# A change to a kernel

A Trainium2 kernel in raw Bass. Each change is traced through the code before it is run; then its result is given, and at the end why.

## The inputs

From the reference program:

~~~python
D_MODEL = 1024
BATCH = 1
SEQ = 1024
DEPTH = 2
N_HEADS = D_MODEL // 128
QK_NOPE_DIM = 64
QK_ROPE_DIM = 32
QK_HEAD_DIM = QK_NOPE_DIM + QK_ROPE_DIM
V_HEAD_DIM = 64
ATTN_WIDTH = N_HEADS * V_HEAD_DIM
Q_LORA_RANK = D_MODEL // 4
KV_LORA_RANK = D_MODEL // 4
ROPE_THETA = 10000.0
Q_BLOCK = 128
FOURIER_WIDTH = D_MODEL // 2
FOURIER_GROUP_DIM = 128
N_FOURIER_GROUPS = FOURIER_WIDTH // FOURIER_GROUP_DIM
N_BRANCHES = 2
NORM_EPS = 1e-6
IN_WIDTH = (Q_LORA_RANK + KV_LORA_RANK + QK_ROPE_DIM + ATTN_WIDTH
            + 2 * FOURIER_WIDTH + N_BRANCHES * D_MODEL)
DEPTH_2 = 1
D_MIX = D_MODEL
ATT_HEADS = 8
ATT_HEAD_DIM = 64
ATT_WIDTH = ATT_HEADS * ATT_HEAD_DIM
KV_LATENT = 128
IDX_HEADS = 8
IDX_DIM = 32
TOPK_MAX = 256
SSM_WIDTH = D_MIX - ATT_WIDTH
GROUP_CH = 16
N_GROUPS = SSM_WIDTH // GROUP_CH
STATE = 64
DT_MIN = 0.001
DT_MAX = 0.1
LN_EPS = 1e-5
RMS_EPS = 1e-6
DEEPNORM_ALPHA = (2 * DEPTH_2) ** 0.25
DEEPNORM_BETA = (8 * DEPTH_2) ** -0.25
def setup_inputs(seed=0):
    out = dict(first_inputs(seed))
    for name, value in second_inputs(seed + 1).items():
        if name != "x":
            out[name + "_2"] = value
    return out
def setup_inputs(seed=0):
    import zlib
    import numpy as np
    out = dict(_drawn_inputs(seed))
    spreads = {}
    factors = {'norm_g': 4.479,
     'q_latent_g': 8.0,
     'kv_latent_g': 8.0,
     'w_uq': 3.597,
     'w_ukv': 3.25,
     'q_head_g': 8.0,
     'k_head_g': 8.0,
     'w_attn_proj': 3.245,
     'b_merge': 8.0,
     'kv_norm_g_2': 8.0,
     'w_uk_2': 3.288,
     'w_uv_2': 2.678,
     'log_dt_2': 64.0,
     'a_re_2': 64.0,
     'a_im_2': 64.0,
     'b_re_2': 64.0,
     'b_im_2': 64.0,
     'c_re_2': 64.0,
     'c_im_2': 64.0,
     'b_glu_2': 64.0,
     'ln_b_2': 5.699}
    for name, (base, spread) in spreads.items():
        noise = np.random.default_rng([zlib.crc32(name.encode()), seed]).standard_normal(out[name].shape)
        drawn = base * np.exp(spread * noise) if base else spread * noise
        out[name] = __import__('jax').numpy.asarray(drawn.astype(out[name].dtype))
    for name, factor in factors.items():
        out[name] = (out[name] * factor).astype(out[name].dtype)
    return out
~~~

## The kernel

This version passes the check below. Parts that the changes do not touch are left out, as marked.

~~~python
from contextlib import ExitStack
import numpy as np
import concourse.bass as bass
from concourse import mybir
ALU = mybir.AluOpType
ACT = mybir.ActivationFunctionType
AX = mybir.AxisListType
F32 = mybir.dt.float32
F32R = mybir.dt.float32r
P = 128
S = 1024
D = 1024
NT = S // P
KD = D // P
L = 2
H = 8
QL = KVL = 256
NOPE, ROPE, VD = 64, 32, 64
# ... lines 19 to 29 left out
UNITS = H * NT
# ... lines 31 to 35 left out
W_SLOTS = 2
# ... lines 37 to 40 left out
IH, ID = 8, 32
TOPK = 256
CH, NG, NST = 16, 32, 64
# ... lines 44 to 46 left out
NPAIR = NG // 2
HP = NPAIR // 4
ALPHA = 2 ** 0.25
LN_EPS = 1e-5
MASKED = -3.0e38
TAKEN = -3.4e38
C2_C, C2_GA, C2_U, C2_GS = 512, 936, 1448, 1960
NIDX = C2_GA - C2_C
S5_LOADS = 4 + 2
LATE = [(3, 7)] + [(t, h) for t in (4, 5, 6) for h in (1, 3, 5, 6, 7)]
START = [("x", 0)] + [s for t in range(NT - 1) for s in (("x", t + 1), ("c", t))] + [("c", NT - 1)]
def start_banks(i):
    return (1 + 2 * i) % 8, (2 + 2 * i) % 8
def qk_steps(h):
    return [1, 2, 3, 5] if h == 1 else [NT * (h - 1) + n for n in (-1, 1, 3, 5)]
QK_TURNS = {u: (h, i) for h in range(1, H) for i, u in enumerate(qk_steps(h))}
class Banks:
    def __init__(self, full, free):
        self.full, self.free = full, free
        self.n = [1] * 8
    def count(self, b):
        return self.n[b]
    def take(self, b):
        self.n[b] += 1
        return self.n[b] - 1
# ... lines 72 to 74 left out
class Steps:
    def __init__(self, eng, sem):
        self.eng, self.sem, self.n = eng, sem, 0
# ... lines 78 to 82 left out
    def link(self, ins):
        self.done(ins)
        self.wait()
def build(nc, a, out):
    with ExitStack() as ctx:
        def sb(name, shape, dt=F32):
            return ctx.enter_context(nc.sbuf_tensor(name, shape, dt))
# ... lines 90 to 93 left out
        def sem(name):
            return ctx.enter_context(nc.semaphore(name))
        PS = ctx.enter_context(nc.psum_tensor("PS", [P, 8, 512], F32))
        hT, hHi = sb2("hT", "hHi", [P, KD, S])
        R0, uHi = sb2("R0", "uHi", [P, 8, 1024])
# ... lines 99 to 104 left out
        ident = sb("ident", [P, P])
# ... lines 106 to 125 left out
        rsum, rinv = sums[:, 0:UNITS], sums[:, UNITS:2 * UNITS]
# ... lines 127 to 138 left out
        r0 = R0[:, :, :].rearrange("p a b -> p (a b)")
# ... lines 140 to 167 left out
        r3a, r3b, r2b, hTf = flat(R3a), flat(R3b), flat(R2b), flat(hT)
        xT = hT
        sel, at = [], 0
        for t in range(NT):
            w = (t + 1) * P
            half, lo = (r2a, at) if t < 7 else (r2b, 0)
            sel.append(half[:, lo:lo + w])
            at += w
        c2 = r2b[:, 1024:2048].rearrange("p (t c) -> p t c", t=NT)
        c2T = r2b[:, 2048:3072]
# ... lines 178 to 185 left out
        UT = r0[:, 4096:8192].rearrange("p (g c) -> p g c", g=NG)
        yT = r0[:, 4096:8192].rearrange("p (k s) -> p k s", k=4)
# ... lines 188 to 193 left out
        CT = flat(u_mid).rearrange("p (i q c) -> p i q c", i=2, q=NPAIR)
        Bb = rt[:, :, :, :].rearrange("p a b c -> p (a b c)").rearrange("p (i q c) -> p i q c", i=2, q=NPAIR)
# ... lines 196 to 204 left out
        K16 = [part(r3a, 0, f)[0:CH].rearrange("p (g c) -> p g c", g=2 * HP) for f in range(2)]
        rot = [part(r3a, 0, f).rearrange("p (i q c) -> p i q c", i=2, q=HP) for f in range(2)]
        TT = [part(r3a, 2048, f).rearrange("p (g c) -> p g c", g=2 * HP) for f in range(2)]
# ... lines 208 to 211 left out
        DT = rinv[0:CH, 0:NG]
        dtmp = kro[0:CH, 0:2 * HP, 0:CH]
        vb = [r3b[:, 0:512], r3b[:, 512:1024]]
        gb = [r3b[:, 1024:1536], r3b[:, 1536:2048]]
# ... lines 216 to 233 stand in the diff
        w_in_slot = [sem(f"w_loaded{s}") for s in range(W_SLOTS)]
        w_used = [sem(f"w_used{s}") for s in range(W_SLOTS)]
        s_const = sem("constants_loaded")
        s_xin = [sem(f"x_loaded{t}") for t in range(NT)]
# ... lines 238 to 294 left out
        s2_glu = sem("glu_ready")
        s2_wk = sem("wuk_loaded")
        s2_wv = sem("wuv_loaded")
# ... lines 298 to 303 stand in the diff
        s2_od = [sem(f"out_tile_written{i}") for i in range(2)]
        s_dve = sem("dve_steps")
        s_act = sem("act_steps")
# ... lines 307 to 323 left out
        marks = {}
        block = ctx.enter_context(nc.Block())
        @block.tensor
        def _(pe):
# ... lines 328 to 330 left out
            def begin(b):
                pe.wait_ge(free[b], bk.take(b))
                return PS[:, b, :]
# ... lines 334 to 339 left out
            for l in range(L):
                pe.wait_ge(s_par, 96 * l + 96)
                b0 = begin(0)
                pe.transpose(b0[:, 0:P], rows[:, :], ident[:, :]).then_inc(full[0], 1)
# ... lines 344 to 365 left out
                for m in range(4):
                    pe.wait_ge(s_uwlo, l * 4 + m + 1)
                    for n in range(2):
# ... lines 369 to 371 left out
                        for k in range(KD):
# ... lines 373 to 375 left out
                            if m == n == k == 0:
                                mm.then_inc(w_used[0], 1)
# ... lines 378 to 382 left out
                for t in range(NT):
                    pe.wait_ge(s_cn, l * NT + t + 1)
                    o = begin(t % 8)
                    for k in range(4):
                        mm = pe.transpose(o[:, k * P:(k + 1) * P], c_tok[:, t, k * P:(k + 1) * P], ident[:, :])
                        if t == k == 0:
                            mm.then_inc(w_used[1], 1)
# ... lines 390 to 408 left out
                for j in range(NT):
                    o = begin(j % 8)
                    e, s0 = j // 4, (j % 4) * P
                    for g in range(FG):
# ... lines 413 to 415 left out
                        if j == g == 0:
                            mm.then_inc(w_used[0], 1)
# ... lines 418 to 442 left out
                def qk_turn(h, i):
                    pe.wait_ge(s_stage, l * 2 * H + 2 * h + i // 2 + 1)
                    o = begin(7)
                    for j in range(4):
                        t = 4 * (i % 2) + j
                        mm = pe.transpose(o[0:QK, j * P:(j + 1) * P], stage[:, i // 2, t, :], ident[:, :])
                        if h == i == j == 0:
                            mm.then_inc(w_used[1], 1)
# ... lines 451 to 502 left out
                pe.transpose(o[:, 0:P], sums[:, :], ident[:, :]).then_inc(full[0], 1)
# ... lines 504 to 548 left out
                for i in range(2 * KD):
# ... lines 550 to 553 left out
                    for t in range(NT):
# ... lines 555 to 557 left out
                        if t == k == 0:
                            mm.then_inc(w_used[(13 + n) % W_SLOTS], 1)
# ... lines 560 to 566 left out
                pe.nop().then_inc(w_used[1], 1)
# ... lines 568 to 587 left out
            pe.transpose(o[:, P:P + KD], rows[0:KD, :], ident[0:KD, 0:KD]).then_inc(full[0], 1)
# ... lines 589 to 618 left out
            def gates(i, last, tiles=range(4)):
                wz = k_of(weights2(i))
                for m in tiles:
                    for n in range(2):
                        b = 2 * m + n
                        o = begin(b)
                        for k in range(KD):
                            mm = pe.matmul(o, wz[:, k, m * P:(m + 1) * P], xT[:, k, n * 512:(n + 1) * 512],
                                           start=(k == 0), stop=(k == 7))
                            if m == n == k == 0 and last is not None:
                                mm.then_inc(w_used[last], 1)
                        mm.then_inc(full[b], 1)
            m1_free = {}
            def s5_kernel(f):
# ... lines 633 to 643 left out
                for k in range(HP):
                    qq = f * HP + k
                    for lo, hi in ((0, CH), (CH, P)):
                        for j, (ct, ca) in enumerate(((CT[:, 0, qq, :], ca_re[p]), (CT[:, 1, qq, :], ca_ni[p]))):
                            for i in range(2):
                                r_ = slice(NST * i, NST * i + NST)
# ... lines 650 to 667 left out
            def s5_outputs(f):
# ... lines 669 to 677 left out
                for k in range(HP):
                    for j, ca in enumerate((ca_re[p], ca_ni[p])):
                        for i in range(2):
                            r_ = slice(NST * i, NST * i + NST)
# ... lines 682 to 688 left out
            for v in range((NT - 2) * IH):
# ... lines 690 to 693 left out
                for n in range((w + 511) // 512):
# ... lines 695 to 697 left out
                    if n == 0 and w > 512 and v == 2 * IH:
                        mm.then_inc(w_used[0], 1)
# ... lines 700 to 719 left out
            for b in range(8):
                o = begin(b)
                for k in range(4):
                    g = 4 * b + k
                    mm = pe.transpose(o[:, k * P:(k + 1) * P], r0[:, g * P:(g + 1) * P], ident[:, :])
                    if b == k == 0:
                        mm.then_inc(w_used[1], 1)
# ... lines 727 to 743 left out
            for i in range(CL):
                o = begin(i)
                for k in range(4):
                    mm = pe.transpose(o[:, k * P:(k + 1) * P], Y[:, i, k * P:(k + 1) * P], ident[:, :])
                    if i == k == 0:
                        mm.then_inc(w_used[1], 1)
# ... lines 750 to 752 left out
            for m in range(4):
                for n in range(2):
                    for br in range(2):
                        b = (4 * m + 2 * n + br) % 8
                        o = begin(b)
                        for k in range(4):
                            mm = pe.matmul(o, wg[:, k, (4 * br + m) * P:(4 * br + m + 1) * P],
                                           yT[:, k, n * 512:(n + 1) * 512], start=(k == 0), stop=(k == 3))
# ... lines 761 to 796 stand in the diff
                pe.wait_ge(free[2 * (u % 2)], bk.count(2 * (u % 2)))
                for j in range(2):
                    if 4 * j > t:
                        continue
                    o = begin(4 + j)
                    for c in range(4 * j, min(4 * j + 4, t + 1)):
# ... lines 803 to 865 stand in the diff
            sp.dma_start(dft_d[:, :], a["c_dft_d"]).then_inc(s_const, 16)
            sp.dma_start(cosT[:, :, :], a["c_cos"].rearrange("(t p) c -> p t c", p=P)).then_inc(s_const, 16)
            sp.dma_start(sinT[:, :, :], a["c_sin"].rearrange("(t p) c -> p t c", p=P)).then_inc(s_const, 16)
            def parameters(l):
                for dst, name, n in [(0, "norm_g", KD), (KD, "q_latent_g", 2), (KD + 2, "kv_latent_g", 2)]:
                    sp.dma_start(rows[dst:dst + n, :], a[name][l].rearrange("(k p) -> k p", p=P)).then_inc(s_par, 16)
                sp.dma_start(rows[KD + 4:N_ROWS, :],
                             a["b_merge"][l].rearrange("b (k p) -> (b k) p", p=P)).then_inc(s_par, 16)
                sp.dma_start(gq[:, :], a["q_head_g"][l].partition_broadcast(P)).then_inc(s_par, 16)
                sp.dma_start(gk[:, :], a["k_head_g"][l].partition_broadcast(P)).then_inc(s_par, 16)
            def chunk(l, i):
# ... lines 877 to 881 left out
                sp.wait_ge(w_used[s], takes)
                slot = W[:, s, 0:4096]
                k512 = slot.rearrange("p (k c) -> p k c", k=8)
                def load(dst, src):
                    sp.dma_start(dst, src).then_inc(w_in_slot[s], 16)
# ... lines 887 to 917 left out
            sp.wait_ge(s_init, 3)
            parameters(0)
            for l in range(L):
                chunk(l, 0)
                chunk(l, 1)
                for t in range(NT):
                    sp.wait_ge(s_xin[t], 16)
                sp.wait_ge(s_xnew, l + 1)
                sp.dma_start(xres.rearrange("(t p) d -> p t d", p=P), x1[:, :, :]).then_inc(s_xsave, 16)
                for i in range(2, 5):
                    chunk(l, i)
                sp.wait_ge(s_o, l + 1)
                chunk(l, 5)
                sp.wait_ge(s_rsT, l + 1)
                sp.dma_start(rsums.rearrange("h (t p) -> (h t) p", p=P), rsT).then_inc(s_rsw, 16)
                sp.wait_ge(s_rsw, 16 * l + 16)
                for h in range(H):
                    r_ = slice(VD * (h % 2), VD * (h % 2) + VD)
                    sp.dma_start(sums_bc[r_, h // 2, :], rsums[h].partition_broadcast(VD)).then_inc(s_bc, 16)
# ... lines 937 to 940 left out
                sp.wait_ge(s_xsave, l * 16 + 16)
                sp.dma_start(x1[:, :, :], xres.rearrange("(t p) d -> p t d", p=P)).then_inc(s_xback, 16)
            sp.wait_ge(s_xnew, L + 1)
            def small(dst, src, q):
                sp.dma_start(dst, src).then_inc(q, 16)
            def load2(i, srcs):
                sl = i % W_SLOTS
                sp.wait_ge(w_used[sl], 1 + L * W_TAKES[sl] + i // W_SLOTS)
                for dst, src in srcs(W[:, sl, 0:4096]):
                    sp.dma_start(dst, src).then_inc(w_in_slot[sl], 16)
# ... lines 951 to 969 left out
            for i, n in enumerate(["c_re_2", "c_im_2"]):
                for hh in range(2):
                    small(craw[:, 4 * i:4 * i + 4, hh * NST:(hh + 1) * NST],
                          a[n][0].rearrange("g c p -> (g c) p").rearrange("(k r) p -> r k p", r=P), s2_par)
            for i, n in enumerate(["b_re_2", "b_im_2"]):
                small(Braw[:, i], a[n][0].rearrange("(q h) p c -> (h p) q c", h=2), s2_par)
            load2(1, cols(C2_U, SW))
            small(xres.rearrange("(t p) d -> p t d", p=P), x1[:, :, :], s_xsave)
            load2(2, cols(C2_GA, AW))
            for f in range(4):
                if f == 2:
                    load2(3, cols(C2_GS, SW))
                if f >= 2:
                    sp.wait_ge(full[7], marks["y", f - 2])
                sp.wait_ge(s2_K, f + 1)
                for j in range(CL):
                    sp.dma_start(TT[f % 2][j * CH:(j + 1) * CH, :, j * CH:P], K16[f % 2][:, :, 0:(CL - j) * CH]
                                 ).then_inc(s2_TT[f % 2], 16)
            load2(4, lambda slot: [(slot.rearrange("p (k c) -> p k c", k=4),
                                    a["w_glu_2"][0].rearrange("(k p) c -> p k c", p=P))])
# ... lines 990 to 1010 stand in the diff
                sp.wait_ge(s2_od[i], 16 * (NT // 2))
        @block.scalar
        def _(act):
# ... lines 1014 to 1018 left out
            def arrive(b):
                act.wait_ge(full[b], bk.take(b) + 1)
                return PS[:, b, :]
            for l in range(L):
                def x_std(t):
                    act.wait_ge(s_xin[t], 16)
                    act.wait_ge(free[t], x_done[t])
                    st.link(act.activation(xn[t], x1[:, t, :], ACT.Square, accum_out=ssx[:, t:t + 1]))
                    act.activation(ssx[:, t:t + 1], ssx[:, t:t + 1], ACT.Sqrt, bias=eps[:, :], scale=1.0 / D
                                   ).then_inc(s_std, 1)
                def rounded_for_u(k):
                    act.activation(uHi[:, k, :], hT[:, k, :], ACT.Copy).then_inc(s_uhi, 1)
                def u_weights(m):
                    if m >= 2:
                        act.wait_ge(s_uwdone, l * 3 + m - 1)
                    act.activation(uwHi[m % 2], w_tile(act, l, 1, m), ACT.Copy).then_inc(s_uwhi, 1)
# ... lines 1035 to 1037 left out
                bk.take(0)
                for i, (what, t) in enumerate(START):
# ... lines 1040 to 1048 left out
                    for j in range(2):
# ... lines 1050 to 1053 left out
                        if j == 0:
                            act.activation(kpe[:, t, :], o[:, QL:QL + ROPE], ACT.Copy).then_inc(free[b[0]], 1)
                    st.wait()
                    act.activation(ssc[:, 2 * t:2 * t + 2], ssc[:, 2 * t:2 * t + 2], ACT.Sqrt, bias=eps[:, :],
                                   scale=1.0 / QL).then_inc(free[b[1]], 1)
# ... lines 1059 to 1065 left out
                for b in range(8):
# ... lines 1067 to 1069 left out
                    act.activation(uT[:, b // 2, (b % 2) * 512:(b % 2 + 1) * 512], o, ACT.Copy).then_inc(free[b], 1)
# ... lines 1071 to 1086 left out
                for j in range(NT):
                    o = arrive(j)
                    act.activation(V[:, j, :], o, ACT.Copy).then_inc(free[j], 1)
# ... lines 1090 to 1093 left out
                act.activation(v_mid, o[0:1, :], ACT.Copy).then_inc(free[0], 1)
                for g in range(FG):
                    bk.take(g)
                    o = arrive(4 + g)
                    act.activation(odd[:, g, :], o, ACT.Copy).then_inc(free[4 + g], 1)
                o = arrive(0)
                act.activation(fT[:, :, S // 2:HF], o[:, 0:FG].unsqueeze(2), ACT.Copy).then_inc(free[0], 1)
# ... lines 1101 to 1105 left out
                def round_h(k):
                    act.activation(hTmp[k], hT[:, k, :], ACT.Copy).then_inc(s_hhi, 1)
                def in_place(k):
                    act.wait_ge(s_hlo, l * KD + k + 1)
                    act.activation(hHi[:, k, :], hT[:, k, :], ACT.Copy).then_inc(s_hin[0], 1)
                for i in range(4):
                    qk_copy(0, i)
                for u in range(UNITS + 1):
                    if u >= 1:
                        bk.take(4)
                        if u % 2 == 0:
                            o = arrive(5)
                            act.activation(PT[1][:, 512:1024], o, ACT.Copy).then_inc(free[5], 1)
                        else:
                            bk.take(5)
                    if u < UNITS:
# ... lines 1122 to 1124 left out
                        act.activation(Pb[u % 2], PS[:, b:b + 2, :].rearrange("p a c -> p (a c)"), ACT.Exp,
                                       bias=negm[:, u:u + 1], accum_out=rsum[:, u:u + 1]).then_inc(free[b], 1)
# ... lines 1127 to 1135 left out
                def round_weights(c):
# ... lines 1137 to 1139 left out
                    act.activation(wHi[c % 2], w, ACT.Copy).then_inc(s_whi, 1)
# ... lines 1141 to 1150 left out
                act.activation(rsT, o[UNITS:P, 0:P], ACT.Copy).then_inc(free[0], 1)
# ... lines 1152 to 1177 left out
                for i in range(2 * KD):
                    n, k = i // KD, i % KD
                    if n == 0:
                        act.wait_ge(s_mT, l * 16 + 2 * k + 2)
                        act.activation(mTmp[k % 2], mT[:, k, :], ACT.Copy).then_inc(s_mhi, 1)
# ... lines 1183 to 1185 left out
                    act.activation(woHi[i % 4], w, ACT.Copy).then_inc(s_ohi, 1)
                    if n == 0:
                        act.wait_ge(s_mlo, l * KD + k + 1)
                        act.activation(mHi[:, k, :], mT[:, k, :], ACT.Copy).then_inc(s_min, 1)
# ... lines 1190 to 1199 left out
            for i in range(6):
                o = arrive(i)
                m, n = i // 2, i % 2
                if m < 2:
                    act.activation(qiT[:, m, n * 512:(n + 1) * 512], o, ACT.Copy).then_inc(free[i], 1)
                    continue
                act.wait_ge(s2_kz, 1)
                for j in range(4):
                    r_ = slice(ID * j, ID * (j + 1))
# ... lines 1209 to 1218 left out
            for i, b in enumerate((7, 0)):
                o = arrive(b).rearrange("p (q h c) -> p q h c", q=NPAIR, h=2)
                act.activation(CT[0:NST, i], o[0:NST, :, 0, :], ACT.Copy, scale=1.0 - 2 * i)
                act.activation(CT[NST:P, i], o[NST:P, :, 1, :], ACT.Copy, scale=1.0 - 2 * i).then_inc(free[b], 1)
# ... lines 1223 to 1234 left out
            def s5_kernel(f):
                p = f % 2
                for i in range(2):
                    o = arrive(i)
                    act.activation(M1[p][:, i], o.rearrange("p (q c) -> p q c", q=HP), ACT.Copy).then_inc(free[i], 1)
# ... lines 1240 to 1259 left out
            for j in range(2):
                o = arrive(j)
                act.activation(c2T[:, j * 512:(j + 1) * 512], o, ACT.Copy).then_inc(free[j], 1)
            for j in range(CL):
                o = arrive(j)
                act.activation(U4[:, :, j, :], o.rearrange("p (g c) -> p g c", g=NG), ACT.Copy).then_inc(free[j], 1)
# ... lines 1266 to 1284 left out
            for i in range(CL):
                o = arrive(i)
                act.activation(yT[:, :, i:S:CL], o.rearrange("p (k c) -> p k c", k=4), ACT.Copy).then_inc(free[i], 1)
# ... lines 1288 to 1294 left out
                    act.activation(vb[i % 2], o, ACT.Identity, bias=pT[:, m:m + 1]).then_inc(free[b], 1)
                    o = arrive(b + 1)
                    act.activation(gb[i % 2], o, ACT.Sigmoid, bias=pT[:, 4 + m:5 + m]).then_inc(free[b + 1], 1)
# ... lines 1298 to 1355 stand in the diff
        def _(dve):
            bk = Banks(full, free)
            st = Steps(dve, s_dve)
            for q in (*full, *free, *w_used, s_xnew):
# ... lines 1360 to 1365 left out
            def arrive(b):
                dve.wait_ge(full[b], bk.take(b) + 1)
                return PS[:, b, :]
            for l in range(L):
# ... lines 1370 to 1374 left out
                def norm(t):
                    dve.wait_ge(s_std, l * NT + t + 1)
                    st.link(dve.reciprocal(rsx[:, t:t + 1], ssx[:, t:t + 1]))
# ... lines 1378 to 1465 left out
                dve.reciprocal(rsh[:, :, :, :], rsh[:, :, :, :]).then_inc(s_hrs, 1)
# ... lines 1467 to 1475 left out
                def head_out(h):
# ... lines 1477 to 1481 left out
                    dve.tensor_copy(dst[:, 1], o[VD:P, :].rearrange("p (a c) -> p a c", c=P)).then_inc(free[6], 1)
# ... lines 1483 to 1495 left out
                for u in range(UNITS + 1):
# ... lines 1497 to 1505 left out
                    if u >= 1:
                        if u % 2 == 1:
                            arrive(5)
                            bk.take(4)
                            dve.tensor_copy(PT[0][:, 0:512], PS[:, 4, :]).then_inc(free[4], 1)
                            dve.tensor_copy(PT[0][:, 512:1024], PS[:, 5, :]).then_inc(free[5], 1)
# ... lines 1512 to 1731 left out
            dve.tensor_tensor(Bb[:, 1], Bb[:, 1], Braw[:, 1], ALU.add).then_inc(s2_prep, 1)
# ... lines 1733 to 1764 left out
            def select(t, part=range(TOPK // 8)):
                for _ in part:
                    st.link(dve.max(m8, sel[t]))
                    st.link(dve.match_replace(sel[t], m8, sel[t], TAKEN))
# ... lines 1769 to 1771 left out
            def scan(f):
                p = f % 2
                dve.wait_ge(s2_w, f + 1)
                for i in range(2):
                    for q in range(HP):
# ... lines 1777 to 1779 left out
                        z = dve.tensor_tensor_scan(st_[p][:, i, q, :], s5c[:, 0, qq:qq + 1].broadcast_to([P, NC]),
# ... lines 1781 to 1791 left out
            scan(2)
            scan(3)
            select(5, range(16, TOPK // 8))
# ... lines 1795 to 1826 stand in the diff
            half_free = {}
            def layer_norm(t):
                x = xt[t % 2]
                dve.wait_ge(s2_sq, t + 1)
                st.link(dve.reciprocal(rsx[:, t:t + 1], rsx[:, t:t + 1]))
# ... lines 1832 to 1844 stand in the diff
                b = 2 * (u % 2)
                arrive(b)
                w = (t + 1) * P
# ... lines 1848 to 1886 stand in the diff
            bk = Banks(full, free)
            st = Steps(pool, s_pool)
            q3 = q_tok.rearrange("p t (h c) -> p t h c", h=H)
            pool.wait_ge(s_const, 64)
            for l in range(L):
# ... lines 1892 to 1896 left out
                def over(gain, n):
                    return gain.unsqueeze(1).broadcast_to([P, NT, n])
                for h in range(H):
# ... lines 1900 to 1903 left out
                    st.link(pool.tensor_tensor(qs, q3[:, :, h, :], rq.broadcast_to([P, NT, QK]), ALU.mult))
                    st.link(pool.tensor_tensor(qs, qs, over(gq[:, :], QK), ALU.mult))
# ... lines 1906 to 1908 left out
                    st.link(pool.tensor_tensor(rtp[:, 3], x1p, sinT[:, :, :], ALU.mult))
                    st.link(pool.tensor_tensor(x1p, rtp[:, 0], rtp[:, 1], ALU.subtract))
# ... lines 1911 to 1913 left out
                    st.link(pool.tensor_tensor(ks[:, :, 0:NOPE], k_tok[:, :, h, :],
                                               rk.broadcast_to([P, NT, NOPE]), ALU.mult))
# ... lines 1916 to 1937 left out
            def prep(f):
                p = f % 2
                if f == 0:
                    pool.wait_ge(free[7], marks["C"][0])
                    pool.wait_ge(free[0], marks["C"][1])
                if f >= 2:
                    pool.wait_ge(full[7], marks["y", f - 2])
# ... lines 1945 to 1973 left out
            def skip(f):
# ... lines 1975 to 1977 left out
                pool.wait_ge(free[3], marks["kernel", f])
# ... lines 1979 to 2020 left out
            def rotate(f):
# ... lines 2022 to 2024 left out
                pool.wait_ge(free[5], marks["states", f])
# ... lines 2026 to 2105 left out
~~~

## The check

Each version is built for the chip and then run in the instruction-level simulator with its race detector on. The run must end, and the outputs must be finite and agree with the reference within bounds. A version can fail by a data race, a semaphore race, a deadlock, NaN or inf, wrong values, a read of memory that it has not written, or a refusal by the build. The simulator fills memory that was never written with NaN and refuses most reads of bytes that still belong to an earlier tile.

## Change 1, to the kernel above

~~~diff
--- before.py
+++ after.py
@@ -216,18 +216,19 @@
         kvg = sinT[:, :, :].rearrange("p a b -> p (a b)")
         qT2 = R3a
         wuk = r3b[:, 2048:2560]
-        wukT = CT.rearrange("p i q c -> p (i q c)").rearrange("p (m c) -> p m c", m=4)
-        wuv = Bb.rearrange("p i q c -> p (i q c)").rearrange("p (h d) -> p h d", h=H)
-        qlT = R0
+        wuv = Bb.rearrange("p i q c -> p (i q c)")
+        kT2 = r0[:, 0:4096].rearrange("p (m s) -> p m s", m=4)
+        v2 = r0[:, 4096:8192].rearrange("p (t c) -> p t c", t=NT)
         Pb2 = [r3b[:, 0:1024], r3b[:, 1024:2048]]
         xt = [r3b[:, 2048:3072], r3b[:, 3072:4096]]
-        lng, lnb = r3a[:, 0:1024], r3a[:, 1024:2048]
-        att = [r3a[:, 2048:2560], r3a[:, 2560:3072]]
-        olT = [r3a[:, 3072:3584], r3a[:, 3584:4096]]
-        PT2 = [hTf[:, i * 4096:(i + 1) * 4096].rearrange("p (k c) -> p k c", k=NT) for i in range(2)]
+        PT2 = [hTf[:, i * 1024:(i + 1) * 1024] for i in range(4)]
+        lng, lnb = hTf[:, 4096:5120], hTf[:, 5120:6144]
+        att = hTf[:, 6144:6656].rearrange("p (m c) -> p m c", m=4)
+        rbc = [hTf[:, 7168 + 512 * i:7680 + 512 * i].rearrange("p (m c) -> p m c", m=4) for i in range(2)]
         tri = dft_d[:, 0:P]
         ki4 = r3b[:, 2304:2304 + KD * 4 * ID].rearrange("p (k c) -> p k c", k=KD)
         xres = nc.dram_tensor("xres", (S, D), F32, kind="Internal").ap()
+        rsums2 = nc.dram_tensor("rsums2", (NT, 2, H // 2, P), F32, kind="Internal").ap()
         rsums = nc.dram_tensor("rsums", (H, S), F32, kind="Internal").ap()
         full = [sem(f"bank_full{b}") for b in range(8)]
         free = [sem(f"bank_free{b}") for b in range(8)]
@@ -298,6 +299,10 @@
         s2_ln = sem("ln_parameters_loaded")
         s2_nm = sem("masked_scores_ready")
         s2_xt = [sem(f"x_tile_loaded{i}") for i in range(2)]
+        s2_ri = sem("second_sums_inverted")
+        s2_rw = sem("second_sums_written")
+        s2_bc = sem("second_sums_spread")
+        s2_gate = sem("attention_gated")
         s2_r = sem("centred_ready")
         s2_sq = sem("ln_std_ready")
         s2_o = sem("out_tile_ready")
@@ -761,36 +766,30 @@
                         mm.then_inc(full[b], 1)
                     marks["glu", 2 * m + n] = (b, bk.count(b))
             gates(5, 0)
-            qT_free = [bk.count(b) for b in range(8)]
             pe.wait_ge(s2_wk, 16)
-            o = begin(0)
             for m in range(4):
-                mm = pe.transpose(o[:, m * P:(m + 1) * P], wuk[:, m * P:(m + 1) * P], ident[:, :])
-                if m == 0:
-                    mm.then_inc(w_used[1], 1)
-            mm.then_inc(full[0], 1)
-            for b in range(8):
-                pe.wait_ge(free[b], qT_free[b] + (b == 0))
-            for h in range(H):
                 for n in range(2):
-                    b = (1 + 2 * h + n) % 8
+                    b = 2 * m + n
                     o = begin(b)
-                    r_ = slice(VD * (h % 2), VD * (h % 2) + VD)
-                    pe.matmul(o, wukT[r_, h // 2, :], qT2[r_, h // 2, n * 512:(n + 1) * 512],
+                    pe.matmul(o, wuk[:, m * P:(m + 1) * P], c2T[:, n * 512:(n + 1) * 512],
                               start=True, stop=True).then_inc(full[b], 1)
-            marks["qlat"] = bk.count(0)
+            pe.nop().then_inc(w_used[1], 1)
+            pe.wait_ge(s2_wv, 16)
+            for t in range(NT):
+                o = begin(t)
+                pe.matmul(o, c2T[:, t * P:(t + 1) * P], wuv, start=True, stop=True).then_inc(full[t], 1)
             marks["attention"] = list(bk.n)
             for b in range(8):
                 pe.wait_ge(free[b], bk.count(b))
-            pe.wait_ge(s2_wv, 16)
             def scores2(u):
                 t, h = u // H, u % H
                 b = 2 * (u % 2)
                 begin(b)
                 w = (t + 1) * P
+                r_ = slice(VD * (h % 2), VD * (h % 2) + VD)
                 for n in range((w + 511) // 512):
-                    mm = pe.matmul(PS[:, b + n, 0:min(512, w - 512 * n)], qlT[:, h, t * P:(t + 1) * P],
-                                   c2T[:, n * 512:min(w, n * 512 + 512)], start=True, stop=True)
+                    mm = pe.matmul(PS[:, b + n, 0:min(512, w - 512 * n)], qT2[r_, h // 2, t * P:(t + 1) * P],
+                                   kT2[r_, h // 2, n * 512:min(w, n * 512 + 512)], start=True, stop=True)
                 mm.then_inc(full[b], 1)
             def p_turn2(u):
                 t = u // H
@@ -803,63 +802,50 @@
                         mm = pe.transpose(o[:, (c % 4) * P:(c % 4 + 1) * P], Pb2[u % 2][:, c * P:(c + 1) * P], ident[:, :])
                     mm.then_inc(full[4 + j], 1)
                 pt2[u] = (bk.count(4), bk.count(5))
-            def latent_out(t, hg):
-                u = H * t + 4 * hg + 3
-                pe.wait_ge(free[4], pt2[u][0])
-                pe.wait_ge(free[5], pt2[u][1])
-                o = begin(6)
+            def pv_pair2(p):
+                t, m = p // 4, p % 4
+                pe.wait_ge(free[4], pt2[2 * p + 1][0])
+                pe.wait_ge(free[5], pt2[2 * p + 1][1])
+                if m == 0:
+                    begin(6)
                 for k in range(t + 1):
-                    mm = pe.matmul(o, c2[:, k, :], PT2[hg][:, k, :], start=(k == 0), stop=(k == t))
-                mm.then_inc(full[6], 1)
-                ol_free[hg] = bk.count(6)
-            def att_out(t):
-                o = begin(7)
-                pe.wait_ge(free[6], ol_free[1])
-                for h in range(H):
-                    mm = pe.matmul(o[:, h * VD:(h + 1) * VD], olT[h // 4][:, (h % 4) * P:(h % 4 + 1) * P], wuv[:, h, :],
-                                   start=True, stop=True)
-                mm.then_inc(full[7], 1)
-            def att_turn(t):
-                pe.wait_ge(free[7], bk.count(7))
-                o = begin(6)
-                for k in range(4):
-                    mm = pe.transpose(o[:, k * P:(k + 1) * P], att[t % 2][:, k * P:(k + 1) * P], ident[:, :])
-                mm.then_inc(full[6], 1)
-                turn_free[0] = bk.count(6)
-            def out_half(t, n, half):
+                    for e in range(2):
+                        h = 2 * m + e
+                        mm = pe.matmul(PS[VD * e:VD * e + VD, 6, m * P:(m + 1) * P], v2[:, k, h * VD:(h + 1) * VD],
+                                       PT2[(2 * p + e) % 4][:, k * P:(k + 1) * P], start=(k == 0), stop=(k == t))
+                if m == 3:
+                    mm.then_inc(full[6], 1)
+            def out_half(t, n, half, b=7):
                 if (n, half) == (1, 0):
-                    pe.wait_ge(free[6], turn_free[0])
+                    pe.wait_ge(s2_gate, t + 1)
                     if t == 0:
                         pe.wait_ge(s2_glu, 8)
                 wo = k_of(weights2(6 + n)) if t == half == 0 else k_of(W[:, n, :])
-                o = begin(6 + n) if half == 0 else PS[:, 6 + n, :]
+                o = begin(b) if half == 0 else PS[:, b, :]
                 for k in range(4 * half, 4 * half + 4):
                     mm = pe.matmul(o, mix[:, k, t * P:(t + 1) * P], wo[:, k, :], start=(k == 0), stop=(k == 7))
                 if half == 1:
-                    mm.then_inc(full[6 + n], 1)
-            pt2, ol_free, turn_free = {}, {}, {}
+                    mm.then_inc(full[b], 1)
+            pt2 = {}
             scores2(0)
             for u in range(H * NT):
                 t, h = u // H, u % H
                 if u + 1 < H * NT:
                     scores2(u + 1)
-                if h == 5:
-                    latent_out(t, 0)
-                if t >= 1:
-                    if h == 1:
-                        latent_out(t - 1, 1)
-                    if h == 2:
-                        att_out(t - 1)
-                    if h == 3:
-                        att_turn(t - 1)
-                    if h >= 4:
-                        out_half(t - 1, 1 - (h - 4) // 2, h % 2)
+                if u >= 2 and u % 2 == 0:
+                    pv_pair2(u // 2 - 1)
+                if h in (1, 3) and t >= 2:
+                    out_half(t - 2, 0, h // 2)
+                if h in (5, 7) and t >= 1:
+                    out_half(t - 1, 1, h // 2 - 2)
                 p_turn2(u)
-            latent_out(NT - 1, 1)
-            att_out(NT - 1)
-            att_turn(NT - 1)
-            for i in range(4):
-                out_half(NT - 1, 1 - i // 2, i % 2)
+            pv_pair2(4 * NT - 1)
+            for half in range(2):
+                out_half(NT - 2, 0, half)
+            for half in range(2):
+                out_half(NT - 1, 1, half, 4)
+            for half in range(2):
+                out_half(NT - 1, 0, half, 5)
         @block.sync
         def _(sp):
             sp.dma_start(ident[:, :], a["c_ident"]).then_inc(s_const, 16)
@@ -990,21 +976,32 @@
             load2(5, cols(0, AW))
             sp.wait_ge(full[7], marks["y", 3])
             small(wuk.rearrange("p (h d) -> p h d", h=H), a["w_uk_2"][0].rearrange("h c d -> c h d"), s2_wk)
-            small(wuv, a["w_uv_2"][0].rearrange("h c d -> c h d"), s2_wv)
+            small(wuv.rearrange("p (h d) -> p h d", h=H), a["w_uv_2"][0].rearrange("h c d -> c h d"), s2_wv)
             for n in range(2):
                 load2(6 + n, lambda slot, n=n: [(slot.rearrange("p (k c) -> p k c", k=KD),
                       a["w_out_2"][0, :, n * 512:(n + 1) * 512].rearrange("(k p) c -> p k c", p=P))])
-            sp.wait_ge(full[0], marks["qlat"])
+            for b in range(8):
+                sp.wait_ge(full[b], marks["attention"][b])
             small(lng, a["ln_g_2"][0].partition_broadcast(P), s2_ln)
             small(lnb, a["ln_b_2"][0].partition_broadcast(P), s2_ln)
             sp.wait_ge(s_xsave, 16 * (L + 1))
+            for t in range(2):
+                small(xt[t], xres[t * P:(t + 1) * P, :], s2_xt[t])
             for t in range(NT):
-                if t >= 2:
-                    sp.wait_ge(s2_od[t % 2], 16 * (t // 2))
-                small(xt[t % 2], xres[t * P:(t + 1) * P, :], s2_xt[t % 2])
+                sp.wait_ge(s2_ri, t + 1)
+                for e in range(2):
+                    sp.dma_start(rsums2[t, e].rearrange("m q -> q m"), rinv[:, H * t + e:H * t + H:2],
+                                 allow_slow_non_contiguous=True).then_inc(s2_rw, 16)
+                sp.wait_ge(s2_rw, 32 * (t + 1))
+                for e in range(2):
+                    small(rbc[t % 2][VD * e:VD * e + VD].rearrange("p m c -> p (m c)"),
+                          rsums2[t, e].rearrange("m q -> (m q)").partition_broadcast(VD), s2_bc)
                 if t >= 1:
                     sp.wait_ge(s2_o, t)
                     small(out[0, (t - 1) * P:t * P, :], xt[(t - 1) % 2], s2_od[(t - 1) % 2])
+                    if t + 1 < NT:
+                        sp.wait_ge(s2_od[(t + 1) % 2], 16 * ((t + 1) // 2))
+                        small(xt[(t + 1) % 2], xres[(t + 1) * P:(t + 2) * P, :], s2_xt[(t + 1) % 2])
             sp.wait_ge(s2_o, NT)
             small(out[0, (NT - 1) * P:, :], xt[(NT - 1) % 2], s2_od[(NT - 1) % 2])
             for i in range(2):
@@ -1298,58 +1295,38 @@
             for b in range(8):
                 o = arrive(b)
                 act.activation(qT2[:, b // 2, (b % 2) * 512:(b % 2 + 1) * 512], o, ACT.Copy).then_inc(free[b], 1)
-            o = arrive(0)
-            act.activation(wukT[:, :, :], o.rearrange("p (m c) -> p m c", m=4), ACT.Copy).then_inc(free[0], 1)
-            for h in range(H):
-                for n in range(2):
-                    b = (1 + 2 * h + n) % 8
-                    o = arrive(b)
-                    act.activation(qlT[:, h, n * 512:(n + 1) * 512], o, ACT.Copy, scale=64.0 ** -0.5
-                                   ).then_inc(free[b], 1)
-            def latent_copy(hg):
-                o = arrive(6)
-                act.activation(olT[hg], o, ACT.Copy).then_inc(free[6], 1)
+            for b in range(8):
+                o = arrive(b)
+                act.activation(kT2[:, b // 2, (b % 2) * 512:(b % 2 + 1) * 512], o, ACT.Copy, scale=64.0 ** -0.5
+                               ).then_inc(free[b], 1)
+            for t in range(0, NT, 2):
+                o = arrive(t)
+                act.activation(v2[:, t, :], o, ACT.Copy).then_inc(free[t], 1)
             def ln_std(t):
                 act.wait_ge(s2_r, t + 1)
                 st.link(act.activation(r2b[:, 3072:4096], xt[t % 2], ACT.Square, accum_out=rsx[:, t:t + 1]))
                 act.activation(rsx[:, t:t + 1], rsx[:, t:t + 1], ACT.Sqrt, bias=epsl[:, :], scale=1.0 / D
                                ).then_inc(s2_sq, 1)
+            bk.n = list(marks["attention"])
+            def turned_high(u):
+                t = u // H
+                if t < 4:
+                    return
+                o = arrive(5)
+                w = (t - 3) * P
+                act.activation(PT2[u % 4][:, 512:512 + w], o[:, 0:w], ACT.Copy).then_inc(free[5], 1)
             for u in range(H * NT):
                 t, h = u // H, u % H
-                if u >= 1:
-                    tp = (u - 1) // H
-                    hp = (u - 1) % H
-                    bk.take(4)
-                    if tp >= 4:
-                        o = arrive(5)
-                        n = tp - 3
-                        act.activation(PT2[hp // 4][:, 4:4 + n, (hp % 4) * P:(hp % 4 + 1) * P],
-                                       o[:, 0:n * P].rearrange("p (k c) -> p k c", k=n), ACT.Copy).then_inc(free[5], 1)
                 b = 2 * (u % 2)
-                bk.take(b)
                 act.wait_ge(s2_nm, u + 1)
                 w = (t + 1) * P
                 act.activation(Pb2[u % 2][:, 0:w], Pb2[u % 2][:, 0:w], ACT.Exp, scale=-1.0,
                                bias=negm[:, u:u + 1], accum_out=rsum[:, u:u + 1]).then_inc(free[b], 1)
-                if h == 5:
-                    latent_copy(0)
-                if t >= 1 and h == 1:
-                    latent_copy(1)
-                if t >= 1 and h == 2:
-                    bk.take(7)
-                if t >= 1 and h == 3:
-                    bk.take(6)
-                if t >= 1 and h == 5:
-                    bk.take(7)
-                if t >= 1 and h == 7:
-                    bk.take(6)
-                if t >= 2 and h == 2:
+                if u >= 1:
+                    turned_high(u - 1)
+                if t >= 2 and h == 6:
                     ln_std(t - 2)
-            bk.take(4)
-            o = arrive(5)
-            act.activation(PT2[1][:, 4:8, 3 * P:4 * P], o.rearrange("p (k c) -> p k c", k=4), ACT.Copy
-                           ).then_inc(free[5], 1)
-            latent_copy(1)
+            turned_high(H * NT - 1)
             ln_std(NT - 2)
             ln_std(NT - 1)
         @block.vector
@@ -1795,32 +1772,34 @@
             select(6)
             select(7, range(0, TOPK // 8 - len(LATE)))
             bk.n = list(marks["attention"])
+            for t in range(1, NT, 2):
+                dve.wait_ge(full[t], bk.n[t])
+                dve.tensor_copy(v2[:, t, :], PS[:, t, :]).then_inc(free[t], 1)
             dve.wait_ge(s2_glu, 8)
             dve.wait_ge(s2_ln, 32)
-            def att_norm(t):
+            def sums_inverted(t):
                 dve.wait_ge(free[2], sums2[t])
-                st.link(dve.reciprocal(rinv[:, H * t:H * t + H], rsum[:, H * t:H * t + H]))
-                o = arrive(7)
-                dve.tensor_tensor(att[t % 2].rearrange("p (h d) -> p h d", h=H), o.rearrange("p (h d) -> p h d", h=H),
-                                  rinv[:, H * t:H * t + H].unsqueeze(2).broadcast_to([P, H, VD]), ALU.mult
-                                  ).then_inc(free[7], 1)
+                dve.reciprocal(rinv[:, H * t:H * t + H], rsum[:, H * t:H * t + H]).then_inc(s2_ri, 1)
             def att_gate(t):
                 o = arrive(6)
+                dve.wait_ge(s2_bc, 32 * (t + 1))
+                dve.tensor_tensor(att, o.rearrange("p (m c) -> p m c", m=4), rbc[t % 2], ALU.mult).then_inc(free[6], 1)
+                dve.wait_ge(free[6], bk.count(6))
                 m = mix[:, 0:4, t * P:(t + 1) * P]
-                dve.tensor_tensor(m, m, o.rearrange("p (k c) -> p k c", k=4), ALU.mult).then_inc(free[6], 1)
-            def residual(t, n):
+                dve.tensor_tensor(m, m, att, ALU.mult).then_inc(s2_gate, 1)
+            def residual(t, n, b=7):
                 x = xt[t % 2]
                 if n == 1:
                     dve.wait_ge(s2_xt[t % 2], 16 * (t // 2 + 1))
-                o = arrive(6 + n)
+                o = arrive(b)
                 xx = x[:, n * 512:(n + 1) * 512]
                 dve.scalar_tensor_tensor(out=xx, in0=xx, scalar=ALPHA, in1=o, op0=ALU.mult, op1=ALU.add
-                                         ).then_inc(free[6 + n], 1)
+                                         ).then_inc(free[b], 1)
                 if n == 1:
-                    half_free[t] = bk.count(7)
+                    half_free[t] = (b, bk.count(b))
                     return
-                dve.wait_ge(free[7], half_free[t])
-                dve.wait_ge(free[6], bk.count(6))
+                dve.wait_ge(free[half_free[t][0]], half_free[t][1])
+                dve.wait_ge(free[b], bk.count(b))
                 st.link(dve.tensor_reduce(ssc[:, NT + t:NT + t + 1], x, AX.X, ALU.add))
                 ts(ssc[:, NT + t:NT + t + 1], ssc[:, NT + t:NT + t + 1], -1.0 / D, None, ALU.mult)
                 dve.tensor_scalar(x, x, ssc[:, NT + t:NT + t + 1], None, ALU.add).then_inc(s2_r, 1)
@@ -1832,13 +1811,12 @@
                 stt(x, x, rsx[:, t:t + 1], lng, ALU.mult, ALU.mult)
                 dve.tensor_tensor(x, x, lnb, ALU.add).then_inc(s2_o, 1)
             def turned(u):
-                t, h = u // H, u % H
-                n = min(4, t + 1)
+                t = u // H
+                w = min(4, t + 1) * P
                 o = arrive(4)
                 if t >= 4:
                     bk.take(5)
-                dve.tensor_copy(PT2[h // 4][:, 0:n, (h % 4) * P:(h % 4 + 1) * P],
-                                o[:, 0:n * P].rearrange("p (k c) -> p k c", k=n)).then_inc(free[4], 1)
+                dve.tensor_copy(PT2[u % 4][:, 0:w], o[:, 0:w]).then_inc(free[4], 1)
             sums2 = {}
             for u in range(H * NT):
                 t, h = u // H, u % H
@@ -1848,39 +1826,35 @@
                 if h == H - 1:
                     sums2[t] = bk.count(b)
                 if u >= 2:
-                    bp = 2 * (u % 2)
-                    dve.wait_ge(full[4 + (((u - 2) // H) >= 4)], bk.count(4 + (((u - 2) // H) >= 4)))
+                    bp = 4 + ((u - 2) // H >= 4)
+                    dve.wait_ge(full[bp], bk.count(bp))
                 dve.tensor_tensor_reduce(Pb2[u % 2][:, 0:w], PS[:, b:b + 2, :].rearrange("p a c -> p (a c)")[:, 0:w],
                                          sel[t], -1.0, 3.4e38, ALU.add, ALU.min, negm[:, u:u + 1]).then_inc(s2_nm, 1)
                 if u >= 1:
                     turned(u - 1)
+                if t >= 1:
+                    if h == 0:
+                        sums_inverted(t - 1)
+                    if h == 2:
+                        att_gate(t - 1)
                 if (t, h) in LATE:
                     i = TOPK // 8 - len(LATE) + LATE.index((t, h))
                     select(7, range(i, i + 1))
-                if h == 5:
-                    bk.take(6)
                 if t >= 2:
                     if h == 0:
+                        residual(t - 2, 1)
+                    if h == 4:
                         residual(t - 2, 0)
-                    if h == 4:
+                    if h == 7:
                         layer_norm(t - 2)
-                if t >= 1:
-                    if h == 1:
-                        bk.take(6)
-                    if h == 2:
-                        att_norm(t - 1)
-                    if h == 3:
-                        att_gate(t - 1)
-                    if h == 6:
-                        residual(t - 1, 1)
             turned(H * NT - 1)
+            sums_inverted(NT - 1)
+            residual(NT - 2, 1)
             residual(NT - 2, 0)
-            bk.take(6)
-            att_norm(NT - 1)
             att_gate(NT - 1)
             layer_norm(NT - 2)
-            residual(NT - 1, 1)
-            residual(NT - 1, 0)
+            residual(NT - 1, 1, 4)
+            residual(NT - 1, 0, 5)
             layer_norm(NT - 1)
         @block.gpsimd
         def _(pool):
~~~

### Trace

1. Hunks in order.
- Views: `kT2` = r0 0:4096, `v2` = r0 4096:8192, `PT2` = four 1024-column slots in hTf, `lng`/`lnb` at hTf 4096:6144, `att` at 6144:6656, `rbc` at 7168:8192. DRAM `rsums2` is new.
- Four semaphores are new.
- PE: K and V are expanded once. `scores2` uses K=64, `pv_pair2` writes bank 6, and `out_half` uses bank 7 (4 and 5 at the end).
- SP: inverse sums go to DRAM and come back broadcast. Tile loads are reordered.
- ACT: K, even V tiles, `turned_high`.
- DVE: odd V tiles, `sums_inverted`, `att_gate`, and moved residuals.

2. Can `pe.nop().then_inc(w_used[1], 1)` release slot 1 while `gates(5)` still reads it? The Trainium skill's PSUM page says an increment on a nop is no completion signal. The eight K matmuls before it each call `begin(b)`, b = 0..7, and wait for ACT's copy of the `gates(5)` result in that bank. Every such matmul has therefore been observed complete before the nop is reached. The nop replaces the one transpose increment, so the total is unchanged. `load2(7)` waits for it; `s2_wk` and `s2_wv` are issued earlier on SP, so there is no cycle.

3. K and V values. `wuk[:, m*P:(m+1)*P]` is [128 latents, heads 2m and 2m+1], and `c2T` is [128, tokens]. Row 64(h%2)+d, chunk h//2 matches `qT2[r_, h // 2]`. The 64^-0.5 scale moved from the query latent to `kT2`. V tile t is `c2T` tile transposed times `wuv`, giving [tokens, 512], one bank.
- ACT drains banks 0,2,4,6. DVE sets `bk.n` from the mark and waits `full[t] >= bk.n[t]` for 1,3,5,7. With n starting at 1, full equals n after the last begin, so this is the right fill.
- PE then waits for all eight frees before scores.

4. Bytes overlaid. `v2` covers `yT`, whose printed reader is the glu matmul, earlier on PE; matmuls complete in program order, and the writers wait on later fills. hTf was `xT`, last read by `gates(5)`. SP loads `lng` only after `full[b] >= marks["attention"][b]` on all banks. `xt` overlaps `wuk` and sits behind the same waits. `qT2` occupies all of r3a, and the old `lng`, `att` and `olT` views there are gone. Some earlier users of these regions are in left-out lines.

5. Score and transpose rotation. At u=0 PE issues scores 0 and 1, then `p_turn2(0)` waits for exp 0. At u=2 `pv_pair2(0)` waits for `free[4]` after `turned(1)`, which DVE does in its trip 2; that needs only scores 2 and transpose 1, both issued. With t >= 4, `turned_high(u-1)` follows exp(u), whose scores PE issued at u-1, so no cycle. The new `bp` is 4 or 5, the bank of the last transpose of u-2, and DVE's `bk.take(5)` keeps its count.

6. Could slot `PT2[u%4]` be overwritten early? For u=4 the reader is pair 0, issued at PE trip 2. `turned(4)` needs `full[4]` from trip 4. For u=63 the reader of 59 is pair 29, at trip 60. PE completion order covers both, for ACT through bank 5 too.

7. Bank 6. `begin(6)` comes at m=0 only, and the eight heads' outputs go to four column blocks and two partition halves. `start` clears bits for the whole bank on the written quadrants. The e=0 and e=1 groups are open together but lie in quadrants 0-1 and 2-3. When m=1 starts, the m=0 groups are already complete, and clearing bits leaves data alone. The sums stand.
For tile t, `begin(6)` runs at (t,2) and waits for `att_gate(t-1)`, in DVE trip (t,2). That trip needs scores 8t+2 and transpose 8t+1, both issued, and pair 4t-1, issued at (t,0). The boundary is tight, but it advances.

8. Inverse sums. `sums_inverted(t)` waits for `free[2]` of head 7, the last exp of the tile. SP waits `s2_ri`, writes two [128,4] strided sources, waits 32(t+1), and broadcasts each to 64 partitions. Entry (e,m) is head 2m+e, matching the bank 6 row half and block.
- Two DMAs share `s2_bc`, but DVE waits for both, and the next tile's pair needs a later `s2_ri`.
- `rbc[t%2]` was last read by `att_gate(t-2)`. DVE waited for that read's `free[6]` before it raised `s2_ri` to t+1.
- `att` is read after `dve.wait_ge(free[6], bk.count(6))`, so the same-engine read-after-write is guarded.

9. Could SP stall DVE? `att_gate(t)` at (t+1,2) needs SP past `s2_o >= t-1`, which is `layer_norm(t-2)` at (t,7). For t=7, `layer_norm(5)` at (7,7) suffices, and the broadcast precedes the wait for `s2_o` 7. Tile 2 loads after out tile 0: `s2_od[0]` 16, then `s2_xt[0]` 32, as `residual(2,1)` expects. Tile 7 loads in SP trip 6. Each `s2_od` ends at 64.

10. Bank 7 order on PE: (0,1), (0,0), (1,1), (1,0) ... (6,1), (6,0). DVE residuals run in the same order. PE's (t-2,0) at h=1 needs the residual of h=0; (t-1,1) at h=5 needs that of h=4. The removed `turn_free` wait is replaced by `s2_gate >= t + 1`, raised by the write of `mix`. At the end tile 7 uses bank 4 then 5. DVE's counts for both match, and `half_free` now carries the bank. Bank 5's free passes from ACT to DVE through PE.

11. LayerNorm. ACT `ln_std(t-2)` at h=6 follows `s2_r` from h=4, and DVE `layer_norm` at h=7 waits for `s2_sq`. The tail order matches.

12. Legality. Operands start at partitions 0 or 64. `att_gate` has at most one PSUM input, and its SBUF inputs start in one quadrant. The four-byte DMA carries `allow_slow_non_contiguous=True`; the Trainium skill does not say whether the builder takes that argument. Four semaphores are added to a total that cannot be formed here.

13. No printed line leads to a fault. The riskiest new access is the single `att`/bank 6 exchange with the DRAM round trip; `free[6]`, `s2_bc` and `s2_gate` close it. The residual risk is the strided DMA and left-out users of hTf and R0. The forecast is a pass.

Verdict before the run: it passes the check (chance of passing: 84 in 100).

### Result

The version passed the check. It also gave the right result on a Trainium2 chip.

## Why change 1 passed

A near version deadlocked:

~~~text
DeadlockException: Deadlock detected!
simulate(): machine quiescent with 35 timeline(s) still parked — deadlock:
  core 0 I-10387: parked on SemWait { wait: SyncWait { sync_type: semaphore, id: 114, ant_name: Some("bank_free6"), wait_mode: sem_ge_imm, wait_value: Some(95), wait_reg: None }, receive_overhead_ns: 29 }
  core 0 I-11713: parked on SemWait { wait: SyncWait { sync_type: semaphore, id: 195, ant_name: Some("second_sums_inverted"), wait_mode: sem_ge_imm, wait_value: Some(2), wait_reg: None }, receive_overhead_ns: 0 }
[cut]
~~~

From that version to this one:

~~~diff
--- before.py
+++ after.py
@@ -54,5 +54,5 @@
 NIDX = C2_GA - C2_C
 S5_LOADS = 4 + 2
-LATE = [(3, 7)] + [(t, h) for t in (4, 5, 6) for h in (1, 2, 5, 6, 7)]
+LATE = [(3, 7)] + [(t, h) for t in (4, 5, 6) for h in (1, 3, 5, 6, 7)]
 START = [("x", 0)] + [s for t in range(NT - 1) for s in (("x", t + 1), ("c", t))] + [("c", NT - 1)]
 def start_banks(i):
@@ -1833,4 +1833,9 @@
                 if u >= 1:
                     turned(u - 1)
+                if t >= 1:
+                    if h == 0:
+                        sums_inverted(t - 1)
+                    if h == 2:
+                        att_gate(t - 1)
                 if (t, h) in LATE:
                     i = TOPK // 8 - len(LATE) + LATE.index((t, h))
@@ -1843,9 +1848,4 @@
                     if h == 7:
                         layer_norm(t - 2)
-                if t >= 1:
-                    if h == 1:
-                        sums_inverted(t - 1)
-                    if h == 3:
-                        att_gate(t - 1)
             turned(H * NT - 1)
             sums_inverted(NT - 1)
~~~

The tightest place is bank 6. At PE trip (t,2), u = 8t+2, `scores2(u + 1)` comes first, then `pv_pair2` with m == 0 calls `begin(6)`. That waits for the free from `att_gate(t - 1)`, and only afterwards does `p_turn2(u)` issue transpose 8t+2.

In this version DVE runs `att_gate` at `if h == 2:`. The `turned(u - 1)` in front of it needs transpose 8t+1, issued at PE trip (t,1), so the gate can run and free the bank.

The near version ran the gate at h == 3. There `turned(u - 1)` needs transpose 8t+2, which sits behind the blocked `begin(6)`: PE waits for DVE and DVE for PE. This rule comes from the code's queue order and waits.

The message fits. A wait on `bank_free6` is parked, and `second_sums_inverted` waits for 2, which is SP at t = 1, so the sums of tile 0 had been inverted and those of tile 1 had not. The likely cycle is the first one, at t = 1, u = 10, over `att_gate(0)`. The message names no engines, and the bank count 95 rests partly on left-out lines. Moving `sums_inverted` to h == 0 keeps it two trips ahead of the gate; at h == 1 it would still be one trip ahead, but that combination with the new gate place was not run. The change to `LATE` only moves `select(7, ...)` steps from h == 2 to h == 3 on DVE; as printed they wait on no other engine, so they are no part of the cycle.

The trace in hindsight. The forecast was right. Step 7 decided it: the gate at (t,2) needs "scores 8t+2 and transpose 8t+1, both issued", and pair 4t-1 from (t,0). Recounted, all three hold. It called the boundary tight but did not state that one trip later the gate would need transpose 8t+2, behind `begin(6)`. Steps 4 and 12 left open the earlier users of hTf and R0, the semaphore total and `allow_slow_non_contiguous=True`; the build accepted the last two, and the simulator run found no race in the overlays. The correct chip result is separate evidence.

To carry over. When a drain of a PSUM bank moves between software-pipelined trips, list every wait the draining engine passes first, such as `turned(u - 1)`, and check that the producer issues each one's increment before it blocks on that bank.
